# A change to a kernel

A Trainium2 kernel in Tile. Each change is traced through the code before it is run; then its result is given, and at the end why.

## The inputs

From the reference program:

~~~python
D_MODEL = 2048
BATCH = 1
SEQ = 512
DEPTH = 1
PLE_DIM = 256
MIX_WIDTH = D_MODEL
LRU_WIDTH = MIX_WIDTH // 2
LRU_BLOCKS = 16
LRU_BLOCK_DIM = LRU_WIDTH // LRU_BLOCKS
CONV_WIDTH = 4
LRU_C = 8.0
HEAD_DIM = 64
N_HEADS = (MIX_WIDTH - LRU_WIDTH) // HEAD_DIM
N_KV = 4
HEADS_PER_KV = N_HEADS // N_KV
KV_W = N_KV * HEAD_DIM
CMP_LEN = 32
CMP_STRIDE = 16
CMP_HIDDEN = 256
SEL_BLOCK = 64
N_SELECT = 16
N_LOCAL_FORCED = 2
WINDOW = 512
Q_BLOCK = 128
SEL_Q_CHUNK = 32
N_BUCKETS = 32
MAX_DISTANCE = 128
D_FF = 4 * D_MODEL
NORM_EPS = 1e-6
NEG_INF = -1e30
FORCE_SCORE = 1e4
IN_SIZES = (LRU_WIDTH, LRU_WIDTH, N_HEADS * HEAD_DIM, KV_W, KV_W, KV_W, KV_W, KV_W, KV_W, 3 * N_HEADS)
IN_DIM = sum(IN_SIZES)
SPLIT_POINTS = tuple(int(v) for v in np.cumsum(IN_SIZES)[:-1])
kernel_name = "hymba_rglru_nsa_hybrid_layer"
~~~

The reference program's inputs, by name, type and shape:

~~~text
x: float32 [1, 512, 2048]
p: float32 [1, 1, 512, 256]
norm_mix_pre: float32 [1, 2048]
norm_mix_post: float32 [1, 2048]
norm_mlp_pre: float32 [1, 2048]
norm_mlp_post: float32 [1, 2048]
w_in: float32 [1, 2048, 4656]
conv_w: float32 [1, 4, 1024]
conv_b: float32 [1, 1024]
lru_wa: float32 [1, 16, 64, 64]
lru_ba: float32 [1, 16, 64]
lru_wx: float32 [1, 16, 64, 64]
lru_bx: float32 [1, 16, 64]
lru_lambda: float32 [1, 1024]
cmp_pe_k: float32 [1, 32, 64]
cmp_w1_k: float32 [1, 2048, 256]
cmp_w2_k: float32 [1, 256, 64]
cmp_pe_v: float32 [1, 32, 64]
cmp_w1_v: float32 [1, 2048, 256]
cmp_w2_v: float32 [1, 256, 64]
rel_bias: float32 [32, 16]
gnorm_lru: float32 [1, 1024]
gnorm_nsa: float32 [1, 1024]
w_out: float32 [1, 2048, 2048]
mlp_w1: float32 [1, 2048, 8192]
mlp_w2: float32 [1, 8192, 2048]
ple_gate: float32 [1, 2048, 2048]
ple_proj: float32 [1, 256, 2048]
~~~

## The kernel

This version passes the check below. Parts that the changes do not touch are left out, as marked.

~~~python
import math
from contextlib import ExitStack
import numpy as np
import concourse.bass as bass
import concourse.tile as tile
from concourse import mybir
F32 = mybir.dt.float32
F32R = mybir.dt.float32r
AF = mybir.ActivationFunctionType
ALU = mybir.AluOpType
AX = mybir.AxisListType
P = 128
S = 512
D = 2048
KT = D // P
DFF = 8192
LW = 1024
NH = 16
NG = 4
R = 4
HD = 64
NB = 4
NCMP = 31
# ... lines 24 to 26 left out
FC = 8
NCHUNK = DFF // P // FC
NTAB = 1039
VW = 280
H = S // 2
PRIO = 20000
HL = 5
ORDER = (1, 2, 6, 7, 5, 4, 3)
GC1 = 0.7978845608028654 * 0.044715
GC0 = 0.7978845608028654
V_MIXPRE, V_MIXPOST, V_MLPPRE, V_MLPPOST = 0, 16, 32, 48
V_GLRU, V_GNSA, V_CW, V_CB, V_BA, V_BX, V_LAM = 64, 72, 80, 112, 120, 128, 136
V_N = 144
def f32(ap):
    return ap.bitcast(F32)
def rev(ap):
    dims = [list(d) for d in ap.ap]
    step, n = dims[-1]
    dims[-1] = [-step, n]
    return bass.AP(tensor=ap.tensor, offset=ap.offset + step * (n - 1), ap=dims)
class Build:
    def __init__(self, tc, ctx, A, out):
        self.tc, self.nc, self.ctx, self.A, self.out = tc, tc.nc, ctx, A, out
    def pool(self, name, bufs=1, side=None, space=None, ctx=None):
        kw = {}
        if side is not None:
            kw["side"] = side
        if space is not None:
            kw["space"] = space
        else:
            kw["reuse_waits"] = "tile"
        return (ctx or self.ctx).enter_context(self.tc.tile_pool(name=name, bufs=bufs, **kw))
    def split(self, hi, lo, src, gain=None):
        nc = self.nc
        if gain is None:
            nc.scalar.activation(hi, src, AF.Copy)
            nc.vector.tensor_tensor(lo, src, f32(hi), op=ALU.subtract)
        else:
            nc.scalar.activation(hi, src, AF.Copy, scale=gain)
            nc.vector.scalar_tensor_tensor(lo, src, gain, f32(hi), op0=ALU.mult, op1=ALU.subtract)
    def wload(self, src, n):
        nc = self.nc
        raw = self.wp.tile([P, 1024], F32, tag="wraw", name="wraw", bufs=3)
        hi = self.wp.tile([P, 1024], F32R, tag="whi", name="whi", bufs=self.wbufs)
        lo = self.wp.tile([P, 1024], F32R, tag="wlo", name="wlo", bufs=self.wbufs)
        nc.sync.dma_start(raw[:, :n], src)
        self.split(hi[:, :n], lo[:, :n], raw[:, :n])
        return hi, lo
    def mm3(self, ps, whi, wlo, ahi, alo, start, stop):
        mm = self.nc.tensor.matmul
        mm(ps, whi, ahi, start=start, stop=False)
        mm(ps, whi, alo, start=False, stop=False)
        mm(ps, wlo, ahi, start=False, stop=stop)
    def gemm(self, pss, srcs, acts):
        nk = len(acts)
        for h in range(0, nk, 8):
            n = min(8, nk - h)
            ws = [self.wload(s[:, h * P:(h + n) * P], n * P) for s in srcs]
            for kk in range(n):
                k = h + kk
                for ps, (hi, lo) in zip(pss, ws):
                    self.mm3(ps, hi[:, kk * P:(kk + 1) * P], lo[:, kk * P:(kk + 1) * P],
                             acts[k][0], acts[k][1], k == 0, k == nk - 1)
    def acc(self, tag="mm"):
        return self.ps.tile([P, S], F32, tag=tag, name="ps_" + tag, bufs=self.psb[tag])
    def sumsq(self, accs, src, first, tmp=None):
        nc = self.nc
        if first:
            nc.scalar.activation(accs, src, AF.Square)
        else:
            sq = self.sp.tile([P, S], F32, tag="sq", name="sq", bufs=1) if tmp is None else tmp
            nc.scalar.activation(sq, src, AF.Square)
            nc.gpsimd.tensor_tensor(accs, accs, sq, op=ALU.add)
    def rms(self, accs, n, name):
# ... lines 101 to 107 stand in the diff
        nc.scalar.activation(s, v, AF.Sqrt)
        nc.vector.reciprocal(r0, s)
        nc.vector.tensor_tensor(e, r0, r0, op=ALU.mult)
        nc.vector.tensor_tensor(e, e, v, op=ALU.mult)
        nc.vector.tensor_scalar(e, e, -0.5, 1.5, op0=ALU.mult, op1=ALU.add)
        nc.vector.tensor_tensor(r, e, r0, op=ALU.mult)
        ps2 = self.acc("t")
        for t in range(NB):
            nc.tensor.matmul(ps2[:, t * P:(t + 1) * P], r[:, t:t + 1].to_broadcast([P, P]), self.ident,
                             start=True, stop=True)
# ... lines 118 to 123 stand in the diff
        wctx, pctx = ExitStack(), ExitStack()
        self.sp = self.pool("stat", ctx=wctx)
        self.wp = self.pool("w", ctx=wctx)
        self.ps = self.pool("ps", space=bass.MemoryType.PSUM, ctx=pctx)
        self.dp = self.pool("dram", space=bass.MemoryType.DRAM)
        self.psb = {"mm": 3, "s": 2, "t": 2, "o": 1}
        self.wbufs = 3
        cp = self.cp
        self.vec = cp.tile([P, V_N], F32, name="vec")
        nc.sync.dma_start(self.vec, A["vecs"])
# ... lines 134 to 139 stand in the diff
        apool = self.pool("a", side=RIGHT, ctx=actx)
        ahi = apool.tile([P, KT, S], F32R, name="ahi")
        alo = apool.tile([P, KT, S], F32R, name="alo")
        acts = [(ahi[:, k, :], alo[:, k, :]) for k in range(KT)]
        with ExitStack() as c0:
            xp = self.pool("x", ctx=c0)
            for k in range(KT):
                xt = xp.tile([P, S], F32, tag="xt", name="xt", bufs=8)
                nc.sync.dma_start(xt, A["xT"][:, k, :])
                self.split(ahi[:, k, :], alo[:, k, :], xt, gain=self.vec[:, V_MIXPRE + k:V_MIXPRE + k + 1])
                self.sumsq(self.sacc[0], xt, k == 0)
# ... lines 151 to 157 stand in the diff
        with ExitStack() as c2:
            self.ap = self.pool("attn", ctx=c2)
            self.compress_phase(acts)
            with ExitStack() as c3:
                self.v_phase(ahi, alo, self.pool("vtmp", ctx=c3))
            self.ap = self.pool("heads", ctx=c2)
            self.kcd = self.ap.tile([P, 2, R, P], F32R, name="kcd")
            nc.vector.memset(f32(self.kcd), 0.0)
            self.vcb = self.ap.tile([P, R, P], F32R, name="vcb")
            nc.vector.memset(f32(self.vcb), 0.0)
            for g in range(NG):
                self.qk_phase(g, acts)
# ... lines 170 to 176 stand in the diff
            self.yacc = [self.yall[:, m // 8, m % 8, :] for m in range(KT)]
            ylctx = ExitStack()
            ylp = self.pool("yl", side=RIGHT, ctx=ylctx)
            yl = []
            for i in range(8):
                t = ylp.tile([P, S], F32, tag="ylt", name="ylt", bufs=2)
                nc.sync.dma_start(t, self.ylru_d[i])
                hi = ylp.tile([P, S], F32R, name=f"ylhi{i}")
                lo = ylp.tile([P, S], F32R, name=f"yllo{i}")
                self.split(hi, lo, t, gain=self.vec[:, V_GLRU + i:V_GLRU + i + 1])
                yl.append((hi, lo))
            for m in range(KT):
                ps = self.acc()
                self.gemm([ps], [A["w_out"][m][:, :LW]], yl)
                nc.vector.tensor_tensor(self.yacc[m], ps, RL, op=ALU.mult)
        with ExitStack() as c3:
            op = self.pool("o", ctx=c3)
            yo = []
            for i in range(8):
                t = op.tile([P, S], F32, tag="ot", name="ot", bufs=3)
                nc.sync.dma_start(t, self.o_d[i])
                self.sumsq(self.sacc[0], t, i == 0)
                hi = op.tile([P, S], F32R, name=f"ohi{i}")
# ... lines 200 to 206 stand in the diff
                t = op.tile([P, S], F32, tag="ot2", name="ot2", bufs=2)
                nc.vector.tensor_tensor(t, ps, RN, op=ALU.mult)
# ... lines 209 to 258 stand in the diff
        if i == 1:
            nc.gpsimd.tensor_tensor(y11, y12, y11, op=ALU.subtract)
        elif i == 2:
            nc.vector.tensor_tensor(t2, y22, y11, op=ALU.subtract)
        elif i == 3:
            nc.gpsimd.tensor_tensor(y12, y22, y12, op=ALU.subtract)
        else:
            nc.vector.tensor_tensor(y21, y21, t2, op=ALU.subtract)
    def combo_split(self, p, Y, t2, u):
        y11, y12, y21, y22 = Y[:, 0, :, :H], Y[:, 0, :, H:], Y[:, 1, :, :H], Y[:, 1, :, H:]
        src = {1: y11, 2: y21, 6: t2, 7: y12, 5: y11, 3: y22, 4: y21}[p]
        self.split(u[:, :, 0, :], u[:, :, 1, :], src)
    def ple_proj(self, cmb, wp):
        nc, A = self.nc, self.A
        pT = wp.tile([P, 2, S], F32, tag="raw", name="pT", bufs=5)
        nc.sync.dma_start(pT, A["pT"])
        u = []
        for k in range(2):
            u.append(cmb.tile([P, 2, S], F32R, tag="cmb", name="pu", bufs=24))
            self.split(u[k][:, 0], u[k][:, 1], pT[:, k])
        for mg in range(4):
            raw = wp.tile([P, 2, 4, P], F32, tag="raw", name="raw", bufs=5)
            nc.sync.dma_start(raw.rearrange("p k j n -> p (k j n)"), A["ple_proj"][mg])
            pss = [self.ps.tile([P, S], F32, tag="pr", name="pr", bufs=7) for _ in range(4)]
            for k in range(2):
                hi = wp.tile([P, 4, P], F32R, tag="shi", name="shi", bufs=HL)
                lo = wp.tile([P, 4, P], F32R, tag="slo", name="slo", bufs=HL)
                self.split(hi, lo, raw[:, k])
                for j in range(4):
                    self.mm3(pss[j], hi[:, j], lo[:, j], u[k][:, 0], u[k][:, 1], k == 0, k == 1)
            for j in range(0, 4, 2):
                t = wp.tile([P, 2, S], F32, tag="wsum", name="ppo", bufs=3)
                for i in range(2):
# ... lines 292 to 357 stand in the diff
        def snap(st, nm):
            st[nm] = T["sn"].tile([P, H], F32, tag="sn" + nm, name="sn" + nm, bufs=1)
# ... lines 360 to 366 stand in the diff
            elif p == 2:
                v.tensor_tensor(z1[:, :H], ps, st["p1"], op=ALU.add)
            elif p == 6:
                v.tensor_tensor(snap(st, "u2"), ps, st["p1"], op=ALU.add)
            elif p == 7:
                v.tensor_tensor(snap(st, "u3"), ps, st["u2"], op=ALU.add)
            elif p == 5:
                v.tensor_tensor(snap(st, "u4"), ps, st["u2"], op=ALU.add)
                v.tensor_tensor(z2[:, H:], ps, st["u3"], op=ALU.add)
            elif p == 4:
                v.tensor_tensor(z2[:, :H], ps, st["u3"], op=ALU.add)
# ... lines 378 to 383 stand in the diff
                if z is not None:
# ... lines 385 to 441 stand in the diff
            for a in range(2):
# ... lines 443 to 449 stand in the diff
            if i == 2:
# ... lines 451 to 460 stand in the diff
                offs = ((-20, (-13, -12, -12, -11, -11, -10, -10, -9, -8, -8, -7)),
                        (-6, (-3, -3, -2, -1, -1, 0, 0, 1, 2, 3, 4)))
            else:
                offs = ((-51, (-49, -48, -48, -45, -43, -41, -39, -37, -35, -33, -31)),
                        (-29, (-26, -24, -24, -20, -18, -16, -14, -5, -4, -3, -2)))
            for g2, (ol, os) in enumerate(offs):
                at(cb + ol, load_y, c, 2 * g2)
                for o, x in zip(os, (1, 2, -1, -3, -2, 6, -4, 7) + ORDER[4:]):
                    if x < 0:
                        at(cb + o, sum_b, -x)
                    else:
# ... lines 472 to 523 stand in the diff
        n = NTAB
        oh = bp.tile([NBUCK + 1, n], F32, name="oh")
        nc.gpsimd.dma_start(oh, A["onehot"])
        rb = bp.tile([NBUCK + 1, NH], F32, name="rb")
        nc.vector.memset(rb[NBUCK:NBUCK + 1, :], NEG)
        nc.gpsimd.dma_start(rb[:NBUCK, :], A["rel_bias"])
        bv = bp.tile([NH, n], F32, name="bv")
        for o in range(0, n, S):
            w = min(S, n - o)
            ps = self.acc("s")
            nc.tensor.matmul(ps[:NH, :w], rb, oh[:, o:o + w], start=True, stop=True)
            nc.scalar.activation(bv[:, o:o + w], ps[:NH, :w], AF.Copy, scale=-1.0)
        self.bv_d = self.dp.tile([NH, n], F32, name="bv_d")
        nc.gpsimd.dma_start(self.bv_d, bv)
    def bias_ap(self, h, off, step, rows):
        t = self.bv_d
        return bass.AP(tensor=t.tensor, offset=t.offset + h * NTAB + off, ap=[[step, rows], [1, S]])
    def softplus(self, pool):
        nc = self.nc
        sp = pool.tile([P, 8, 8], F32, name="spt")
        lam = self.vec[:, V_LAM:V_LAM + 8]
        al, e, d, s, s2, q, mx = (sp[:, i, :] for i in range(7))
        v = nc.vector
        v.tensor_scalar(mx, lam, -1.0, 0.0, op0=ALU.mult, op1=ALU.max)
        v.scalar_tensor_tensor(al, mx, 2.0, lam, op0=ALU.mult, op1=ALU.add)
        nc.scalar.activation(e, al, AF.Exp, scale=-1.0)
        v.tensor_scalar(d, e, 2.0, None, op0=ALU.add)
        v.reciprocal(d, d)
        v.tensor_tensor(s, e, d, op=ALU.mult)
        v.tensor_tensor(s2, s, s, op=ALU.mult)
        v.tensor_scalar(q, s2, 1.0 / 15, None, op0=ALU.mult)
        for c in (13, 11, 9, 7, 5, 3):
            v.scalar_tensor_tensor(q, q, 1.0 / c, s2, op0=ALU.add, op1=ALU.mult)
        v.scalar_tensor_tensor(q, q, 1.0, s, op0=ALU.add, op1=ALU.mult)
        v.scalar_tensor_tensor(q, q, 2.0, mx, op0=ALU.mult, op1=ALU.add)
        self.sp8 = self.cp.tile([P, 2, 8], F32, name="sp8")
        v.tensor_scalar(self.sp8[:, 0, :], q, 8.0, None, op0=ALU.mult)
        v.tensor_scalar(self.sp8[:, 1, :], q, -8.0, None, op0=ALU.mult)
    def lru_phase(self, acts):
        nc, A = self.nc, self.A
        V = self.vec
        with ExitStack() as c1:
            lp = self.pool("lru", ctx=c1)
            gw = {}
            for nm in ("lru_wa", "lru_wx"):
                hi = lp.tile([P, 1024], F32R, name=nm + "hi")
                lo = lp.tile([P, 1024], F32R, name=nm + "lo")
                raw = lp.tile([P, 1024], F32, tag="graw", name="graw", bufs=1)
                nc.sync.dma_start(raw, A[nm])
                self.split(hi, lo, raw)
                gw[nm] = (hi, lo)
            def tl(tag, bufs=2, dt=F32, w=S):
                return lp.tile([P, w], dt, tag=tag, name="l_" + tag, bufs=bufs)
            for i in range(8):
                col = lambda o: V[:, o + i:o + i + 1]
                ps = self.acc()
                self.gemm([ps], [A["w_in"][i]], acts)
                up = tl("up", w=S + 3)
                nc.vector.memset(up[:, :3], 0.0)
                nc.vector.tensor_tensor(up[:, 3:], ps, self.R1, op=ALU.mult)
                xc = tl("xc")
                cw = [V[:, V_CW + 8 * k + i:V_CW + 8 * k + i + 1] for k in range(4)]
                nc.vector.tensor_scalar(xc, up[:, 0:S], cw[0], col(V_CB), op0=ALU.mult, op1=ALU.add)
                for k in range(1, 4):
                    nc.vector.scalar_tensor_tensor(xc, up[:, k:k + S], cw[k], xc, op0=ALU.mult, op1=ALU.add)
                xh, xl = tl("xh", dt=F32R), tl("xl", dt=F32R)
                self.split(xh, xl, xc)
                r, ig = tl("r"), tl("ig")
                for nm, dst, bo in (("lru_wa", r, V_BA), ("lru_wx", ig, V_BX)):
                    pg = self.acc("s")
                    hi, lo = gw[nm]
                    self.mm3(pg, hi[:, i * P:(i + 1) * P], lo[:, i * P:(i + 1) * P], xh, xl, True, True)
                    nc.scalar.activation(dst, pg, AF.Sigmoid, bias=col(bo))
                a, th = tl("a"), tl("th")
                nc.scalar.activation(a, r, AF.Exp, scale=self.sp8[:, 1, i:i + 1])
                nc.scalar.activation(th, r, AF.Tanh, scale=self.sp8[:, 0, i:i + 1])
                nc.scalar.activation(r, a, AF.Square)
                nc.vector.scalar_tensor_tensor(th, r, 1.0, th, op0=ALU.add, op1=ALU.mult)
                nc.scalar.activation(th, th, AF.Sqrt)
# ... lines 603 to 605 left out
                nc.vector.tensor_tensor_scan(h, a, th, 0.0, op0=ALU.mult, op1=ALU.add)
                ps = self.acc()
                self.gemm([ps], [A["w_in"][8 + i]], acts)
                zg, z2 = tl("zg"), tl("z2")
                nc.vector.tensor_tensor(zg, ps, self.R1, op=ALU.mult)
                nc.scalar.activation(z2, zg, AF.Square)
                nc.gpsimd.tensor_scalar(z2, z2, GC1, GC0, op0=ALU.mult, op1=ALU.add)
                nc.gpsimd.tensor_tensor(z2, z2, zg, op=ALU.mult)
                nc.scalar.activation(z2, z2, AF.Tanh)
                nc.vector.scalar_tensor_tensor(z2, z2, 1.0, zg, op0=ALU.add, op1=ALU.mult)
                nc.vector.scalar_tensor_tensor(h, h, 0.5, z2, op0=ALU.mult, op1=ALU.mult)
                nc.sync.dma_start(self.ylru_d[i], h)
                self.sumsq(self.sacc[1], h, i == 0)
    def compress_phase(self, acts):
        nc, A, ap = self.nc, self.A, self.ap
        N = NG * NCMP
        self.vct = ap.tile([P, NG, HD], F32, name="vct")
        self.kcT = ap.tile([P, NG, NCMP], F32, name="kcT")
        with ExitStack() as c:
            kp = self.pool("cmp", ctx=c)
# ... lines 626 to 633 left out
            for kv in range(2):
                ck = kp.tile([P, NG, S], F32, tag="ck", name="ck", bufs=2)
                for j in range(2):
                    ps = self.acc()
                    self.gemm([ps], [A["w_in"][16 + 2 * kv + j]], acts)
                    for e in range(2):
                        src, rr = ps[64 * e:64 * e + 64, :], self.R1[64 * e:64 * e + 64, :]
                        g = 2 * j + e
                        nc.vector.tensor_tensor(ck[0:64, g, :], src, rr, op=ALU.mult)
                        nc.vector.tensor_tensor(ck[64:128, g, :S - 1], src[:, 1:], rr[:, 1:], op=ALU.mult)
                bh = kp.tile([P, 16, NG, NCMP], F32R, tag="bh", name="bh", bufs=1)
                bl = kp.tile([P, 16, NG, NCMP], F32R, tag="bl", name="bl", bufs=1)
                for j in range(16):
                    src = ck[:, :, 2 * j:2 * j + 16 * (NCMP - 1) + 1:16]
# ... lines 648 to 651 left out
                for q in range(4):
                    hi, lo = self.wload(A["cmp_w1_v" if kv else "cmp_w1_k"][:, q * 1024:(q + 1) * 1024], 1024)
                    for jj in range(4):
# ... lines 655 to 658 left out
                        mm = nc.tensor.matmul
# ... lines 660 to 691 left out
    def v_phase(self, ahi, alo, vp):
        nc, A, ap = self.nc, self.A, self.ap
# ... lines 694 to 698 left out
        for c in range(2):
            pss = [self.acc(t) for t in ("mm", "mm", "mm", "o")]
            k0 = 0
            while k0 < KT:
                n = min(3, KT - k0)
                hi, lo = self.wload(A["w_v"][c][:, k0 * VW:(k0 + n) * VW], n * VW)
                for kk in range(n):
                    k = k0 + kk
                    sl = slice(kk * VW, (kk + 1) * VW)
                    for t in range(NB):
                        o, mm = pss[t][:, :VW], nc.tensor.matmul
# ... lines 710 to 714 left out
            for t in range(NB):
                src = pss[t][:, :256].rearrange("p (b d) -> p b d", d=HD)
                rc = self.r1[:, t:t + 1]
                hi, lo = (self.vv[:, t, 4 * c:4 * c + 4, i * HD:(i + 1) * HD] for i in range(2))
# ... lines 719 to 730 left out
    def qk_phase(self, g, acts):
        nc, A, ap = self.nc, self.A, self.ap
# ... lines 733 to 744 left out
        ps = self.acc()
        self.gemm([ps], [A["w_in"][20 + 3 * g + 2]], acts)
        t = ap.tile([P, S], F32, tag="qt", name="kt", bufs=1)
        nc.vector.tensor_tensor(t, ps, self.R1, op=ALU.mult)
        self.KH = ap.tile([P, 2, S], F32R, tag="kh", name="kh", bufs=1)
        self.KL = ap.tile([P, 2, S], F32R, tag="kl", name="kl", bufs=1)
        for b in range(2):
            src = slice(64 * b, 64 * b + 64)
# ... lines 753 to 756 left out
    def group_attention(self, g):
        nc, A, ap = self.nc, self.A, self.ap
        mm = nc.tensor.matmul
# ... lines 760 to 769 left out
        for r in range(R):
            pr = slice(32 * r, 32 * r + 32)
# ... lines 772 to 786 left out
        nc.scalar.activation(pc, pc, AF.Exp, scale=-1.0)
# ... lines 788 to 800 left out
        for r in range(R):
# ... lines 802 to 805 left out
            st = ap.tile([P, 2, NB, 2], F32, tag="st", name="st", bufs=2)
# ... lines 807 to 825 left out
                    pt_ = ap.tile([P, n], F32, tag=f"P{qt}", name="P", bufs=3)
# ... lines 827 to 842 left out
            def evict(pt, n):
                hi = ap.tile([P, S], F32R, tag="pth", name="pth", bufs=4)
                lo = ap.tile([P, S], F32R, tag="ptl", name="ptl", bufs=4)
                self.split(hi[:, :n], lo[:, :n], pt[:, :n])
                return hi, lo
            last = None
            def pv_mm(kt, b, hl, o):
                vs = self.vv[:, kt, 2 * g + b, :]
                n = S - kt * P
                for x in hl:
                    nonlocal last
                    last = (po[:, :n], vs, x[:, o:o + n])
                    work.append(last)
            work = []
            for b in range(2):
# ... lines 858 to 865 left out
                hl = evict(pt, S)
# ... lines 867 to 873 left out
            hl = evict(pt, S)
# ... lines 875 to 901 left out
def layout(i):
    A = {}
# ... lines 904 to 912 left out
    base = 2 * LW + LW
# ... lines 914 to 927 left out
        A[n] = b.reshape(P, 1024)
    A["cmp_pe"] = np.stack([i[n][0].reshape(16, P).T for n in ("cmp_pe_k", "cmp_pe_v")], axis=1)
    for n in ("cmp_w1_k", "cmp_w1_v"):
        A[n] = i[n][0].reshape(16, P, 256).transpose(1, 0, 2).reshape(P, 16 * 256)
# ... lines 932 to 936 left out
    A["mlp_w1"] = _tiles(i["mlp_w1"][0])
    A["mlp_w2"] = np.stack([_tiles(x) for x in i["mlp_w2"][0].reshape(NCHUNK, FC * P, D)])
    A["ple_gate"] = _tiles(i["ple_gate"][0])
# ... lines 940 to 955 left out
    A = {n: np.ascontiguousarray(a) for n, a in layout({k: np.asarray(v) for k, v in inputs.items()}).items()}
# ... lines 957 to 961 left out
~~~

## The check

Each version is built for the chip and then run in the instruction-level simulator with its race detector on. The run must end, and the outputs must be finite and agree with the reference within bounds. A version can fail by a data race, a semaphore race, a deadlock, NaN or inf, wrong values, a read of memory that it has not written, or a refusal by the build. The simulator fills memory that was never written with NaN and refuses most reads of bytes that still belong to an earlier tile. Tile gives a tile its slot at its first write; tiles of one tag take their slots in the order in which the code first writes them, while other ready work may be reordered; a deadlock over slots is found when the kernel is built.

## Change 1, to the kernel above

~~~diff
--- before.py
+++ after.py
@@ -101,7 +101,9 @@
         nc = self.nc
         ps = self.acc("t")
         for t in range(NB):
-            nc.tensor.matmul(ps[:, t:t + 1], accs[:, t * P:(t + 1) * P], self.ones, start=True, stop=True)
+            for i, a in enumerate(accs):
+                nc.tensor.matmul(ps[:, t:t + 1], a[:, t * P:(t + 1) * P], self.ones,
+                                 start=i == 0, stop=i == len(accs) - 1)
         sm = self.cp.tile([P, 6, NB], F32, tag="rsm" + name, name="rsm" + name)
         v, s, r0, e, r, _ = (sm[:, i, :] for i in range(6))
         nc.vector.tensor_scalar(v, ps[:, :NB], 1.0 / n, EPS, op0=ALU.mult, op1=ALU.add)
@@ -118,6 +120,8 @@
         rb = self.cp.tile([P, S], F32, tag="rb", name="rb" + name, bufs=1)
         nc.scalar.activation(rb, ps2, AF.Copy)
         return r, rb
+    def sqrt_table(self):
+        self.nc.scalar.activation(self.scrap, self.ones, AF.Sqrt)
     def run(self):
         tc, nc, A = self.tc, self.nc, self.A
         self.cp = self.pool("const")
@@ -134,6 +138,7 @@
         self.ident = cp.tile([P, P], F32, name="ident")
         self.ones = cp.tile([P, 1], F32, name="ones")
         nc.vector.memset(self.ones, 1.0)
+        self.scrap = cp.tile([P, 1], F32, name="scrap")
         self.sacc = [self.sp.tile([P, S], F32, name=f"sacc{i}", tag="sacc", bufs=2) for i in range(2)]
         RIGHT, LEFT = "right", "left"
         actx = ExitStack()
@@ -151,7 +156,7 @@
             nc.sync.dma_start(self.ident, A["ident"])
             self.bias_tables(c0)
             self.softplus(xp)
-        self.r1, self.R1 = self.rms(self.sacc[0], D, "a")
+        self.r1, self.R1 = self.rms([self.sacc[0]], D, "a")
         self.ylru_d = self.dp.tile([8, P, S], F32, name="ylru_d")
         self.o_d = self.dp.tile([8, P, S], F32, name="o_d")
         self.lru_phase(acts)
@@ -170,7 +175,7 @@
                 if g == NG - 1:
                     actx.close()
                 self.group_attention(g)
-            RL = self.rms(self.sacc[1], LW, "l")[1]
+            RL = self.rms([self.sacc[1]], LW, "l")[1]
             yctx = ExitStack()
             yp = self.pool("y", side=RIGHT, ctx=yctx)
             self.yall = yp.tile([P, 2, KT // 2, S], F32, name="yall")
@@ -200,7 +205,7 @@
                 lo = op.tile([P, S], F32R, name=f"olo{i}")
                 self.split(hi, lo, t, gain=self.vec[:, V_GNSA + i:V_GNSA + i + 1])
                 yo.append((hi, lo))
-            RN = self.rms(self.sacc[0], LW, "n")[1]
+            RN = self.rms([self.sacc[0]], LW, "n")[1]
             for m in range(KT):
                 ps = self.acc()
                 self.gemm([ps], [A["w_out"][m][:, LW:]], yo)
@@ -209,50 +214,13 @@
                 nc.vector.tensor_tensor(self.yacc[m], self.yacc[m], t, op=ALU.add)
                 self.sumsq(self.sacc[1], self.yacc[m], m == 0)
         ylctx.close()
-        RO = self.rms(self.sacc[1], D, "o")[1]
+        RO = self.rms([self.sacc[1]], D, "o")[1]
         wctx.close()
         pctx.close()
-        h1_d = self.h1_d = self.dp.tile([KT, P, S], F32, name="h1_d")
-        self.f_d = self.dp.tile([DFF // P, P, S], F32, name="f_d")
         with ExitStack() as cm:
             self.ps = self.pool("ps2", space=bass.MemoryType.PSUM, ctx=cm)
             self.psb = {"t": 1}
-            self.mlp(cm, h1_d, RO, yctx)
-            RF = self.rms(self.msum, D, "f")[1]
-            yctx = self.ybctx
-        self.ps = self.pool("ps3", space=bass.MemoryType.PSUM)
-        self.psb = {"mm": 4, "s": 1, "t": 2, "o": 1}
-        self.wp = self.pool("w3")
-        with ExitStack() as c6:
-            gp = self.pool("g", ctx=c6)
-            ahi = gp.tile([P, KT, S], F32R, name="a3hi")
-            alo = gp.tile([P, KT, S], F32R, name="a3lo")
-            acts = [(ahi[:, k, :], alo[:, k, :]) for k in range(KT)]
-            for k in range(KT):
-                ht = gp.tile([P, S], F32, tag="ht", name="ht", bufs=4)
-                nc.sync.dma_start(ht, h1_d[k])
-                t = gp.tile([P, S], F32, tag="yt", name="yt3", bufs=2)
-                eng = nc.gpsimd if k % 2 else nc.vector
-                eng.tensor_tensor(t, self.yacc[k], RF, op=ALU.mult)
-                nc.vector.scalar_tensor_tensor(self.yacc[k], t, self.vec[:, V_MLPPOST + k:V_MLPPOST + k + 1], ht,
-                                               op0=ALU.mult, op1=ALU.add)
-                self.split(ahi[:, k, :], alo[:, k, :], self.yacc[k])
-            m = 0
-            while m < KT:
-                w = 2 if m == 0 else 1
-                pss = [self.acc() for _ in range(w)]
-                self.gemm(pss, [A["ple_gate"][m + i] for i in range(w)], acts)
-                for i, ps in enumerate(pss):
-                    sg = gp.tile([P, S], F32, tag="sg", name="sg", bufs=2)
-                    nc.scalar.activation(sg, ps, AF.Sigmoid)
-                    pp = gp.tile([P, S], F32, tag="pp", name="pp", bufs=3)
-                    nc.sync.dma_start(pp, self.pp_d[m + i])
-                    ot = gp.tile([P, S], F32, tag="fo", name="fo", bufs=3)
-                    nc.vector.tensor_tensor(ot, sg, pp, op=ALU.mult)
-                    nc.vector.tensor_tensor(ot, ot, self.yacc[m + i], op=ALU.add)
-                    nc.sync.dma_start(self.out[:, m + i, :], ot)
-                m += w
-        yctx.close()
+            self.back(cm, RO, yctx)
     def combo_sum(self, i, Y, t2):
         nc = self.nc
         y11, y12, y21, y22 = Y[:, 0, :, :H], Y[:, 0, :, H:], Y[:, 1, :, :H], Y[:, 1, :, H:]
@@ -292,66 +260,76 @@
                     nc.scalar.activation(t[:, i], pss[j + i], AF.Copy)
                 m = 4 * mg + j
                 nc.sync.dma_start(self.pp_d[m:m + 2].rearrange("a p n -> p a n"), t)
-    def mlp(self, cm, h1_d, RO, yctx):
+    def back(self, cm, RO, yctx):
         nc, A, tc = self.nc, self.A, self.tc
         v, g, act = nc.vector, nc.gpsimd, nc.scalar
+        V = self.vec
+        self.h1_d = self.dp.tile([KT, P, S], F32, name="h1_d")
+        self.f_d = self.dp.tile([DFF // P, P, S], F32, name="f_d")
         self.pp_d = self.dp.tile([KT, P, S], F32, name="pp_d")
-        self.msum = self.pool("stat2", ctx=cm).tile([P, S], F32, name="msum")
+        msum = self.pool("stat2", ctx=cm).tile([P, S], F32, name="msum")
         wp = self.pool("wm", ctx=cm)
         t2p = self.pool("t2", ctx=cm)
         cmb = self.pool("cmb", ctx=cm)
-        cA = ExitStack()
-        cmb2 = self.pool("cmb2", ctx=cA)
-        self.ybctx = ExitStack()
+        x2 = ExitStack()
+        xp = self.pool("x2", ctx=x2)
         self.ple_proj(cmb, wp)
         prio = tc.high_priority(offset=PRIO)
         prio.__enter__()
-        with ExitStack() as c5:
-            xp = self.pool("x2", ctx=c5)
-            for k in range(KT):
-                xt = xp.tile([P, S], F32, tag="xt", name="xt2", bufs=2)
-                nc.sync.dma_start(xt, A["xT"][:, k, :])
-                y = self.yall[:, k // 8, k % 8, :]
-                eng = g if k % 3 == 2 else v
-                eng.tensor_tensor(y, y, RO, op=ALU.mult)
-                v.scalar_tensor_tensor(y, y, self.vec[:, V_MIXPOST + k:V_MIXPOST + k + 1], xt,
-                                       op0=ALU.mult, op1=ALU.add)
-                nc.sync.dma_start(h1_d[k], y)
-                self.sumsq(self.msum, y, k == 0, xt)
-        RM = self.rms(self.msum, D, "m")[1]
         region = tc.manual_schedule()
         region.__enter__()
         T = {}
         hooks = {}
+        L = HL - 1
+        strips = []
         def at(j, fn, *a):
             hooks.setdefault(j, []).append((fn, a))
+        def raw_tile():
+            return wp.tile([P, 1024], F32, tag="raw", name="raw", bufs=5)
+        def sum_tile(name="wsum"):
+            return wp.tile([P, 1024], F32, tag="wsum", name=name, bufs=3)
+        def unit(pool=cmb, shape=(P, 2, 2, H), bufs=24):
+            return pool.tile(list(shape), F32R, tag="cmb", name="cmb", bufs=bufs)
+        def bank():
+            return self.ps.tile([P, 2, H], F32, tag="pr", name="pr", bufs=7)
+        def load_p(q, src, i, c):
+            q[i, c] = raw_tile()
+            nc.sync.dma_start(q[i, c], src[i][:, c * 1024:(c + 1) * 1024])
+        def add_plain(base, src, acts, evict, offs=(-7, -6, -5, -4)):
+            q = {}
+            st = {"ps": {}}
+            for c, oo in enumerate((offs, (-3, 1, 2, 3))):
+                for i in range(4):
+                    at(base + oo[i], load_p, q, src, i, c)
+            for s in range(4):
+                for i in range(4):
+                    strips.append(("plain", q, acts, i, s, evict, st))
         def load_a(q, m, nm):
-            r, c = (0, 1)[nm[0] == "2"], (0, 1)[nm[1] == "2"]
-            q[nm] = wp.tile([P, 1024], F32, tag="raw", name="raw", bufs=5)
+            r, c = int(nm[0]) - 1, int(nm[1]) - 1
+            q[nm] = raw_tile()
             nc.sync.dma_start(q[nm], A["mlp_w1"][m + r][:, c * 1024:(c + 1) * 1024])
         def load_b(q, c, m):
             for r in range(2):
-                t = wp.tile([P, 1024], F32, tag="raw", name="raw", bufs=5)
+                t = raw_tile()
                 nc.sync.dma_start(t, A["mlp_w2"][c][m + r])
                 q[f"{r + 1}1"], q[f"{r + 1}2"] = t[:, :512], t[:, 512:]
         def sums(q, n, which):
             if which == 1:
+                t = sum_tile()
+                q["s1"] = t[:, :n]
                 if n == 512:
-                    t = wp.tile([P, 1024], F32, tag="wsum", name="wsum", bufs=3)
-                    q["s1"], q["s2"] = t[:, :512], t[:, 512:]
-                else:
-                    q["s1"] = wp.tile([P, 1024], F32, tag="wsum", name="wsum", bufs=3)
+                    q["s2"] = t[:, n:]
                 g.tensor_tensor(q["s1"], q["21"], q["22"], op=ALU.add)
             elif which == 2:
                 if n != 512:
-                    q["s2"] = wp.tile([P, 1024], F32, tag="wsum", name="wsum", bufs=3)
+                    q["s2"] = sum_tile()
                 g.tensor_tensor(q["s2"], q["s1"], q["11"], op=ALU.subtract)
                 g.tensor_tensor(q["21"], q["11"], q["21"], op=ALU.subtract)
             else:
                 g.tensor_tensor(q["s2"], q["12"], q["s2"], op=ALU.subtract)
         NAME = {1: "11", 2: "12", 6: "s2", 7: "21", 5: "s1", 3: "s2", 4: "22"}
-        strips = []
-        def add_pair(n, q, units, sink, st):
+        def add_pair(n, q, units, sink):
+            st = {}
             for p in ORDER:
                 for s in range(n // 512):
                     strips.append((n, q, units, p, s, sink, st))
@@ -360,7 +338,7 @@
             return st[nm]
         def z_evict(p, ps, st):
             if p == 1:
-                st["z"] = T["z"].tile([P, 2, S], F32, tag="z", name="z", bufs=2)
+                st["z"] = T["sn"].tile([P, 2, S], F32, tag="z", name="z", bufs=2)
             z1, z2 = st["z"][:, 0, :], st["z"][:, 1, :]
             if p == 1:
                 act.activation(snap(st, "p1"), ps, AF.Copy)
@@ -378,6 +356,43 @@
             else:
                 v.tensor_tensor(z1[:, H:], ps, st["u4"], op=ALU.add)
             return st["z"].rearrange("p a n -> p (a n)") if p == ORDER[-1] else None
+        up = [unit(shape=(P, 2, S)) for _ in range(KT)]
+        sq_last = []
+        def h1_step(k):
+            xt = xp.tile([P, S], F32, tag="xt", name="xt2", bufs=7)
+            nc.sync.dma_start(xt, A["xT"][:, k, :])
+            y = self.yall[:, k // 8, k % 8, :]
+            (g if k % 8 in (1, 3, 4, 6, 7) else v).tensor_tensor(y, y, RO, op=ALU.mult)
+            v.scalar_tensor_tensor(xt, y, V[:, V_MIXPOST + k:V_MIXPOST + k + 1], xt, op0=ALU.mult, op1=ALU.add)
+            act.activation(y, xt, AF.Copy, scale=V[:, V_MLPPRE + k:V_MLPPRE + k + 1])
+            self.split(up[k][:, 0], up[k][:, 1], y)
+            nc.sync.dma_start(self.h1_d[k], xt)
+            T["xt", k] = xt
+        def h1_square(k):
+            xt = T["xt", k]
+            if k == 0:
+                act.activation(msum, xt, AF.Square)
+            else:
+                act.activation(xt, xt, AF.Square)
+                if k == KT - 1:
+                    sq_last.append(xt)
+                else:
+                    g.tensor_tensor(msum, msum, xt, op=ALU.add)
+        def h1_norm():
+            self.sqrt_table()
+            T["RM"] = self.rms([msum] + sq_last, D, "m")[1]
+            x2.close()
+            T["c2"] = ExitStack()
+            T["cmb2"] = self.pool("cmb2", ctx=T["c2"])
+        def plain_a(i, ps, st):
+            if i % 2 == 0:
+                st["z"] = sum_tile("fz")
+            t = st["z"][:, (i % 2) * S:(i % 2 + 1) * S]
+            v.tensor_tensor(t, ps, T["RM"], op=ALU.mult)
+            v.scalar_tensor_tensor(t, t, 0.0, t, op0=ALU.max, op1=ALU.mult)
+            if i % 2:
+                nc.sync.dma_start(self.f_d[i - 1:i + 1].rearrange("a p n -> p a n"),
+                                  st["z"].rearrange("p (a n) -> p a n", a=2))
         def sink_a(m):
             def f(p, ps, st):
                 z = z_evict(p, ps, st)
@@ -385,57 +400,43 @@
                     v.scalar_tensor_tensor(z, z, 0.0, z, op0=ALU.max, op1=ALU.mult)
                     nc.sync.dma_start(self.f_d[m:m + 2].rearrange("a p n -> p a n"), st["z"])
             return f
-        def sink_b(c, m):
-            def f(p, ps, st):
-                z = z_evict(p, ps, st)
-                if z is not None:
-                    y = self.yb[m // 2]
-                    if c == 0:
-                        act.activation(y, z, AF.Copy)
-                    else:
-                        g.tensor_tensor(y, y, z, op=ALU.add)
-                    if c == NCHUNK - 1:
-                        for i in (m, m + 1):
-                            self.sumsq(self.msum, self.yacc[i], i == 0, st["z"][:, i - m, :])
-            return f
         ua = {}
         def prep_a(p):
-            pool = cmb2 if p == 3 else cmb
-            ua[p] = [pool.tile([P, 2, 2, H], F32R, tag="cmb", name="cmb", bufs=4 if p == 3 else 24)
-                     for _ in range(4)]
+            own = p == ORDER[-1]
+            ua[p] = [unit(T["cmb2"] if own else cmb, bufs=4 if own else 24) for _ in range(4)]
             for gk in range(0, 8, 2):
-                for a, b in {1: [(0, 0)], 2: [(1, 0)], 6: [(0, 1), (1, 1)]}.get(p, []):
-                    for i in range(2):
-                        k = 8 * a + gk + i
-                        t = self.yall[:, a, gk + i, b * H:(b + 1) * H]
-                        v.scalar_tensor_tensor(t, t, self.vec[:, V_MLPPRE + k:V_MLPPRE + k + 1],
-                                               RM[:, b * H:(b + 1) * H], op0=ALU.mult, op1=ALU.mult)
                 Y, t2 = self.yall[:, :, gk:gk + 2, :], None
+                for a, b, e in {1: [(0, 0, v)], 2: [(1, 0, v)], 6: [(0, 1, g), (1, 1, g)]}.get(p, []):
+                    t = Y[:, a, :, b * H:(b + 1) * H]
+                    e.tensor_tensor(t, t, T["RM"][:, b * H:(b + 1) * H].unsqueeze(1).to_broadcast([P, 2, H]),
+                                    op=ALU.mult)
                 if p == 6:
                     t2 = t2p.tile([P, 2, H], F32, tag="t2", name="t2", bufs=1)
-                    self.combo_sum(1, Y, t2)
-                    self.combo_sum(2, Y, t2)
-                    self.combo_sum(4, Y, t2)
-                    self.combo_sum(3, Y, t2)
+                    for i in (1, 2, 4, 3):
+                        self.combo_sum(i, Y, t2)
                 self.combo_split(p, Y, t2, ua[p][gk // 2])
         def post_prep():
             yctx.close()
+            self.ybctx = ExitStack()
             T["sn"] = self.pool("sn", side="right", ctx=self.ybctx)
-            T["z"] = T["sn"]
-        L = HL - 1
+        add_plain(0, [A["mlp_w1"][m] for m in range(4)], up, plain_a, (-12, -11, -10, -9))
+        for k in range(KT):
+            at(k - 4, h1_step, k)
+            at(k - 2, h1_square, k)
+        at(14, h1_norm)
         npa = DFF // P // 2
-        for i in range(npa):
-            q, b = {}, 14 * i
-            add_pair(1024, q, ua, sink_a(2 * i), {})
+        for i in range(2, npa):
+            q, b = {}, 16 + 14 * (i - 2)
+            add_pair(1024, q, ua, sink_a(2 * i))
             for nm, o in (("11", -12), ("12", -11), ("21", -10), ("22", -9)):
-                at(b + o, load_a, q, 2 * i, nm)
-            at(b - 8, sums, q, 1024, 1)
-            at(b - 6, sums, q, 1024, 2)
+                at(b + (o if i > 2 else o // 2), load_a, q, 2 * i, nm)
+            at(b - (8 if i > 2 else 4), sums, q, 1024, 1)
+            at(b - (6 if i > 2 else 3), sums, q, 1024, 2)
             at(b + 6 - L, sums, q, 1024, 4)
         for i, p in enumerate(ORDER):
-            at(max(0, 2 * i - 1), prep_a, p)
-        at(2 * len(ORDER) - 2, post_prep)
-        base = 14 * npa
+            at(14 + max(1, 2 * i), prep_a, p)
+        at(14 + 2 * len(ORDER), post_prep)
+        base = len(strips)
         ub = [{} for _ in range(NCHUNK)]
         def load_y(c, gk):
             T["fy"] = Y = T["sn"].tile([P, 2, 2, S], F32, tag="fy", name="fy", bufs=1)
@@ -443,7 +444,7 @@
                 k0 = c * FC + 4 * a + gk
                 nc.sync.dma_start(Y[:, a], self.f_d[k0:k0 + 2].rearrange("a p n -> p a n"))
         def prep_b(c, p):
-            u = cmb.tile([P, 2, 2, H], F32R, tag="cmb", name="cmb", bufs=24)
+            u = unit()
             ub[c].setdefault(p, []).append(u)
             self.combo_split(p, T["fy"], T.get("t2"), u)
         def sum_b(i):
@@ -451,10 +452,37 @@
                 T["t2"] = t2p.tile([P, 2, H], F32, tag="t2", name="t2", bufs=1)
             self.combo_sum(i, T["fy"], T.get("t2"))
         def open_y():
-            cA.close()
+            T["c2"].close()
             yp = self.pool("y2", side="right", ctx=self.ybctx)
-            self.yb = [yp.tile([P, 2 * S], F32, name=f"yc{m}") for m in range(KT // 2)]
-            self.yacc = [self.yb[m // 2][:, (m % 2) * S:(m % 2 + 1) * S] for m in range(KT)]
+            T["yb"] = [yp.tile([P, 2 * S], F32, name=f"yc{m}") for m in range(KT // 2)]
+        def y_of(m):
+            return T["yb"][m // 2][:, (m % 2) * S:(m % 2 + 1) * S]
+        def b_square(m, st):
+            z = st["z"].rearrange("p a n -> p (a n)")
+            act.activation(z, T["yb"][m // 2], AF.Square)
+            for i in range(2):
+                zi = z[:, i * S:(i + 1) * S]
+                if m == KT - 2:
+                    sq_last.append(zi)
+                elif m + i == 0:
+                    g.tensor_scalar(msum, zi, 1.0, 1.0, op0=ALU.mult, op1=ALU.mult)
+                else:
+                    g.tensor_tensor(msum, msum, zi, op=ALU.add)
+        def sink_b(c, m):
+            def f(p, ps, st):
+                z = z_evict(p, ps, st)
+                if z is not None:
+                    y = T["yb"][m // 2]
+                    if c == 0:
+                        act.activation(y, z, AF.Copy)
+                    else:
+                        (v if c == NCHUNK - 1 else g).tensor_tensor(y, y, z, op=ALU.add)
+                    if c == NCHUNK - 1:
+                        if m == KT - 2:
+                            b_square(m, st)
+                        else:
+                            at(T["j"] + 3, b_square, m, st)
+            return f
         for c in range(NCHUNK):
             cb = base + 56 * c
             if c == 0:
@@ -472,52 +500,128 @@
                         at(cb + o, prep_b, c, x)
             for i in range(KT // 2):
                 q, b = {}, cb + 7 * i
-                add_pair(512, q, ub[c], sink_b(c, 2 * i), {})
+                add_pair(512, q, ub[c], sink_b(c, 2 * i))
                 at(b - 13, load_b, q, c, 2 * i)
                 at(b - 9, sums, q, 512, 1)
                 at(b - 8, sums, q, 512, 2)
                 at(b + 3 - L, sums, q, 512, 4)
+        last = len(strips)
+        ug = []
+        T["h"] = {}
+        def load_h(k, n):
+            if n == 4:
+                t = T["sn"].tile([P, 2, 2, S], F32, tag="fy", name="hy", bufs=1).rearrange("p a b n -> p (a b) n")
+            else:
+                t = T["sn"].tile([P, 2, S], F32, tag="z", name="hz", bufs=2)
+            nc.sync.dma_start(t, self.h1_d[k:k + n].rearrange("a p n -> p a n"))
+            for i in range(n):
+                T["h"][k + i] = t[:, i, :]
+        def b_norm():
+            T["RF"] = self.rms([msum] + sq_last, D, "f")[1]
+        def h2_step(k):
+            y = y_of(k)
+            (g if k % 2 else v).tensor_tensor(y, y, T["RF"], op=ALU.mult)
+            v.scalar_tensor_tensor(y, y, V[:, V_MLPPOST + k:V_MLPPOST + k + 1], T["h"][k], op0=ALU.mult, op1=ALU.add)
+            ug.append(unit(shape=(P, 2, S)))
+            self.split(ug[k][:, 0], ug[k][:, 1], y)
+        def load_pp(m):
+            t = T["sn"].tile([P, 2, S], F32, tag="z", name="pz", bufs=2)
+            nc.sync.dma_start(t, self.pp_d[m:m + 2].rearrange("a p n -> p a n"))
+            T["pp", m], T["pp", m + 1] = t[:, 0], t[:, 1]
+        def plain_g(m0):
+            def f(i, ps, st):
+                m = m0 + i
+                t = sum_tile("og")[:, :S]
+                act.activation(t, ps, AF.Sigmoid)
+                v.tensor_tensor(t, t, T["pp", m], op=ALU.mult)
+                v.tensor_tensor(t, t, y_of(m), op=ALU.add)
+                nc.sync.dma_start(self.out[:, m, :], t)
+            return f
+        at(last - 30, load_h, 0, 4)
+        at(last, self.sqrt_table)
+        at(last, b_norm)
+        for k in range(4, 8, 2):
+            at(last, load_h, k, 2)
+        for k in range(KT):
+            at(last + max(0, k - 3), h2_step, k)
+        at(last + 1, load_h, 8, 4)
+        at(last + 4, load_h, 12, 2)
+        at(last + 6, load_h, 14, 2)
+        for m in range(0, KT, 4):
+            b = len(strips)
+            add_plain(b, [A["ple_gate"][m + i] for i in range(4)], ug, plain_g(m), (-12, -11, -10, -7) if m == 0 else (-7, -6, -5, -4))
+            at(b + 12, load_pp, m)
+            at(b + 13, load_pp, m + 2)
         N = len(strips)
         hl = {}
         def split_strip(j):
-            n, q, units, p, s, sink, st = strips[j]
+            kind, q, units, p, s = strips[j][:5]
             hi = wp.tile([P, 512], F32R, tag="shi", name="shi", bufs=HL)
             lo = wp.tile([P, 512], F32R, tag="slo", name="slo", bufs=HL)
-            self.split(hi, lo, q[NAME[p]][:, s * 512:(s + 1) * 512])
+            if kind == "plain":
+                src = q[p, s // 2][:, (s % 2) * 512:(s % 2 + 1) * 512]
+            else:
+                src = q[NAME[p]][:, s * 512:(s + 1) * 512]
+            self.split(hi, lo, src)
             hl[j] = (hi, lo)
-        bank, done, wait = [], [], []
-        for j in range(min(hooks), N + 2):
+        def plain_mm(j, k):
+            _, q, units, i, s, evict, st = strips[j]
+            if i not in st["ps"]:
+                st["ps"][i] = bank().rearrange("p a n -> p (a n)")
+            hi, lo = hl[j]
+            u = units[4 * s + k]
+            self.mm3(st["ps"][i], hi[:, k * P:(k + 1) * P], lo[:, k * P:(k + 1) * P], u[:, 0], u[:, 1],
+                     s + k == 0, s == 3 and k == 3)
+        cur, wait = [], []
+        j = min(hooks)
+        while j < N or wait:
+            T["j"] = j
+            if j in (base, last):
+                for w in wait:
+                    w[0](*w[1:4])
+                wait = []
+                if j == base:
+                    open_y()
             for fn, a in hooks.pop(j, []):
                 fn(*a)
-            if j == base:
-                for w in wait:
-                    w[0](*w[1:])
-                wait = []
-                open_y()
             if 0 <= j + L < N:
                 split_strip(j + L)
-            if "z" in T:
-                for w in wait[:2]:
-                    w[0](*w[1:])
-                wait = wait[2:]
+            for _ in range(2):
+                if wait and ("RM" if wait[0][4] else "sn") in T:
+                    w = wait.pop(0)
+                    w[0](*w[1:4])
             if 0 <= j < N:
-                n, q, units, p, s, sink, st = strips[j]
-                if s == 0:
-                    if not bank:
-                        bank = [self.ps.tile([P, 2, H], F32, tag="pr", name="pr", bufs=7)]
-                    ps = bank[0][:, len(bank) - 1, :]
-                    bank.append((sink, p, ps, st))
-                hi, lo = hl.pop(j)
-                u = units[p][2 * s:2 * s + 2]
-                last = n // 512 - 1
-                for k in range(4):
-                    self.mm3(ps, hi[:, k * P:(k + 1) * P], lo[:, k * P:(k + 1) * P], u[k // 2][:, k % 2, 0, :],
-                             u[k // 2][:, k % 2, 1, :], s + k == 0, s == last and k == 3)
-                if s == last and (len(bank) == 3 or j == N - 1):
-                    wait += bank[1:]
-                    bank = []
+                kind, q, units, p, s, sink, st = strips[j]
+                if kind == "plain":
+                    if s == 0 and p == 0:
+                        for k in range(4):
+                            for i in range(4):
+                                plain_mm(j + i, k)
+                    elif s:
+                        for k in range(4):
+                            plain_mm(j, k)
+                    if s == 3:
+                        wait.append((sink, p, st["ps"][p], st, True))
+                else:
+                    nk = kind // 512
+                    if s == 0:
+                        if not cur:
+                            cur = [bank()]
+                        cur.append((sink, p, cur[0][:, len(cur) - 1, :], st, False))
+                    ps = cur[-1][2]
+                    hi, lo = hl.pop(j)
+                    u = units[p][2 * s:2 * s + 2]
+                    for k in range(4):
+                        self.mm3(ps, hi[:, k * P:(k + 1) * P], lo[:, k * P:(k + 1) * P], u[k // 2][:, k % 2, 0, :],
+                                 u[k // 2][:, k % 2, 1, :], s + k == 0, s == nk - 1 and k == 3)
+                    if s == nk - 1 and (len(cur) == 3 or j == last - 1):
+                        wait += cur[1:]
+                        cur = []
+            j += 1
+        assert not hooks
         region.__exit__(None, None, None)
         prio.__exit__(None, None, None)
+        self.ybctx.close()
     def bias_tables(self, c0):
         nc, A = self.nc, self.A
         bp = self.pool("bias", ctx=c0)
~~~

### Trace

1. The diff in order.
 - `rms` takes a list and accumulates several [P,S] tiles into one PSUM column. `sqrt_table` and a [P,1] `scrap` are new.
 - Four earlier callers of `rms` pass one-element lists.
 - `mlp` and the separate gate phase become `back`. `x2` opens above `cmb` with 7 `xt` slots, and `cmb2` now opens only inside `h1_norm`.
 - Helpers `raw_tile`, `sum_tile`, `unit`, `bank`, `add_plain` are new. Two plain products (first 4 MLP tiles, and the gate) join the strip list.
 - `h1_step`, `h1_square`, `h1_norm`, `plain_a` are new. `prep_a` scales by RM alone.
 - `b_square`, `sink_b`, `b_norm`, `h2_step`, `load_pp`, `plain_g` replace the old tail. The strip loop gets plain kinds and a tagged `wait` list.

2. `rms` in PSUM. Can `start=i == 0` on column t+1 spoil column t? For each t the inner loop runs to the end of `accs` first, so the groups never interleave. The Trainium skill's PSUM page says a first matmul clears bits over the bank and not data, so a finished column keeps its sum. Tags `t` for `ps` and `ps2` share one bank, but `ps` is last read by `tensor_scalar`, which leads to `r` before `ps2` is written. Closed.

3. `sqrt_table`. `self.ones` is set by a memset before any call, `scrap` is only written, and both are SBUF operands of ScalarE. Legal.

4. Strip geometry. Plain gives 16 strips (0..15). Pairs i=2..31 give 30·14=420, so `base`=436. B gives 8·8·7=448, so `last`=884. The gate gives 64, so N=948. The A products number 210 and the B products 448, both even, so no half bank crosses `base` or `last`. The last hook from `load_pp` is 884+48+13=945, below 948.

5. `raw`, 5 slots. c=0 loads go at -12..-9, c=1 loads at -3, 1, 2, 3. The load at 1 needs one slot back: `q[0,0]` is last read by the split of strip 4, at j=0. The loads at 2 and 3 follow the splits of strips 5 and 6, at j=1 and j=2. For i=2 the offsets halve to -6,-6,-5,-5, hence j=10,10,11,11. `q[3,0]` ended at j=3, `q[0,1]` at j=8, `q[1,1]` at j=9, `q[2,1]` at j=10. Every load finds a slot.

6. `wsum`, 3 slots. `s1` comes at 12, `s2` at 13, the first `fz` at 14 when `RM` exists. At j=15 the entry for i=2 asks for a fourth tile. Are all three busy? The first `fz` was stored by `plain_a(1,...)` at j=14, so its slot frees when that DMA ends, and the pool takes free slots. Closed on that ground. `s1` and `s2` stay live until about j=25 without harm.

7. `cmb`, 24 slots. `up` takes 16, `prep_a(1)` at 15 and `prep_a(2)` at 16 take 8. `prep_a(6)` at 18 needs four: `up[0..3]` are last read at j=0, and all plain matmuls are issued by j=15. Closed. PSUM `pr`: four plain banks are evicted by j=16; strips 16..27 use three more, and the fourth product bank at j=28 reuses a plain one. With `t` that is 8 banks.

8. Space. Late in B: left `wm` 20+12+20, `cmb` 96, `t2` 2, `stat2` 2 = 152 KiB; right `sn` 8+4+8 and `y2` 32 = 52 KiB. The sum is 204 KiB = 208896 bytes. Printed constants: 576 + 512 + 32 + 32 + 6·96 + 2048 + 64 = 3840, total 212736 against about 208 KiB. Constants in left-out lines cannot be added; the growth is one 32-byte tile. No failure can be shown.

9. Values of `plain_a`. `up` holds `xt` times gain without RM, and the output is multiplied by `RM` per column, which commutes with the contraction. `prep_a` scales the same quadrants once each by RM. Closed.

10. `sq_last`. It is created once: `sq_last = []`. At k=15 (j=13) `h1_square` does `sq_last.append(xt)`, an `x2` tile. `h1_norm` at j=14 runs `self.rms([msum] + sq_last, D, "m")` and then `x2.close()`. At j=884 `b_square(14)` appends two more views, both halves of `z`. Is the list emptied between? No printed line of `h1_norm`, `post_prep`, `open_y`, `b_square` or `b_norm` clears or rebinds it. So `self.rms([msum] + sq_last, D, "f")` iterates over [msum, xt15, z0, z1]: four TensorE reads per column, the second from a tile of a pool closed 870 trips earlier.

11. What that read does to slots. A tile's release depends on all its accessors, so `xt15` is held until the `b_norm` matmuls. `x2` was 7·2 KiB = 14 KiB directly above `cmb`; `cmb2` opens in its place with 4·4 KiB = 16 KiB and covers all of `x2`. `prep_a(3)` at j=26 writes all four `cmb2` tiles, so it must await `xt15`. The `b_norm` matmuls come after the A strips for p=3, which read `ua[3]`. `ua[3]` waits for the release of `xt15`, the release waits for `b_norm`, and `b_norm` follows `ua[3]` through `f_d`, B and `msum`. That is a cycle under the fixed order.

12. If the closed pool were instead freed without that late accessor, the read would meet bytes of `cmb2`, or a refusal of a stale tile; and even with old bytes intact, RF would gain the squares of h1's last tile, a wrong norm. `msum` itself is restarted by `g.tensor_scalar(msum, zi, ...)` at m+i=0, so the stale term is pure excess.

13. Remaining tail. `load_h(0,4)` at 854 takes `fy` after the last `prep_b` of chunk 7 (its offsets lie before 828). The `z` reads in `b_norm` precede the `hz` loads in hook order. These close.

14. Weighing. The stale entry in `sq_last` is certain on every schedule. It is met first as a circular wait over the reused `x2` bytes, found while building; a refused stale read or a wrong RF are the next candidates. The forecast is a deadlock.

Verdict before the run: it deadlocks (chance of passing: 6 in 100).

### Result

The version deadlocked.

~~~text
DeadlockException: Deadlock detected!
  line 1062, in kernel: build(nc, A)
  line 1054, in build: with tile.TileContext(nc) as tc:
~~~

## Why change 1 failed

Another version passed the same check. Against the failing version:

~~~diff
--- before.py
+++ after.py
@@ -381,6 +381,7 @@
         def h1_norm():
             self.sqrt_table()
             T["RM"] = self.rms([msum] + sq_last, D, "m")[1]
+            sq_last.clear()
             x2.close()
             T["c2"] = ExitStack()
             T["cmb2"] = self.pool("cmb2", ctx=T["c2"])
~~~

`sq_last` is created once, as `[]`. `h1_square` appends `xt` at k = 15, a tile of the `x2` pool, and `h1_norm` reads it through `self.rms([msum] + sq_last, D, "m")` before `x2.close()`. Nothing empties the list. `b_square` appends the two halves of `z` for m = 14, so `b_norm` calls `rms` on four operands, the second being that old `xt`.

A tile's release depends on all its accessors (the language rule that decides the case), so this `xt` is released only after the matmuls of `b_norm`. The pool `cmb2` is opened after `x2.close()`, and `prep_a` for p = 3 writes its four tiles. If these take the bytes of `x2`, as the order of the pools suggests, they wait for `xt`. `b_norm` in turn needs `msum` and `z`, which come from the B products, which read `f_d`, written from products that use `ua[3]`. The circle is closed.

The message says only `Deadlock detected!` and names no pair, so which tile waits on `xt` is likely, not shown. The repair's one line, `sq_last.clear()`, stands after the first `rms` and removes the stale read. It also removes a wrong term from RF, so it is a cure. In the kernel before the change each `rms` took one accumulator and no such list existed.

On a chip. The build stops while the instructions are being ordered, so no program exists and nothing reaches a chip.

The trace in hindsight. The forecast was right. Step 10 decided it: `sq_last` is never emptied, so `b_norm` reads `xt` of a closed pool; step 11 turned that into the circle. The passing version's one added line confirms the stale entry as the cause.

Step 8 holds: its printed constants sum to 3840, tag `rb` rightly counts once since it has `bufs=1`, and the step says itself that constants in left-out lines cannot be added.

Step 6 is loose in "`s1` and `s2` stay live until about j=25": `s1` is last read by the split of strip 25, at j=21, and only `s2` lasts to j=25; nothing hangs on it.

Step 12 names only `cmb2` for the bytes that a late read would meet. `open_y` closes `cmb2` at j=436 and opens `y2`, and by the sums of step 8 the right-hand pools then reach down almost to the end of `cmb`, so at j=884 those bytes would more likely belong to `y2`.

Step 11's overlay of `cmb2` on `x2` is an inference about placement. The passing version settles the doubts on space, `raw`, `wsum` and `cmb` slots, since it keeps all those lines.

To carry over. When a list of tiles gathered for one reduction is used again for a later one, check that it is emptied between the uses: a leftover tile of a closed pool gains a late reader, and its release moves behind everything that reader waits for.
